# A change to a kernel

A Trainium2 kernel in Tile for eight cores. Each change is traced through the code before it is run; then its result is given, and at the end why.

## The inputs

From the reference program:

~~~python
D_MODEL = 1024
BATCH = 1
SEQ = 512
DEPTH = 2
N_MIXERS = 2
N_CONV = (DEPTH + 1) // 2
N_ATTN = DEPTH // 2
CONV_WIDTH = 31
N_HEADS = 16
HEAD_DIM = D_MODEL // N_HEADS
BLOCK_Q = 128
PEER_HEADS = 8
PEER_DQ = 256
PEER_DQH = PEER_DQ // 2
N_KEYS = 128
N_EXPERTS = N_KEYS * N_KEYS
PEER_TOPK = 16
PEER_CHUNK = 128
ADA_CHUNKS = 6
EPS = 1e-6
kernel_name = 'hybrid_conv_stickbreak_peer_adaln'
_drawn_inputs = setup_float32
def setup_float32(seed: int = 0) -> dict:
    key = jax.random.key(0)
    ks = jax.random.split(key, 24)
    D = D_MODEL
    n = jax.random.normal
    f = jnp.float32
    inv = D ** -0.5
    return {
        'x': n(ks[0], (BATCH, SEQ, D), f),
        'c': n(ks[1], (BATCH, D), f),
        'ada_w': n(ks[2], (DEPTH, D, ADA_CHUNKS * D), f) * (0.5 * inv),
        'ada_b': n(ks[3], (DEPTH, ADA_CHUNKS * D), f) * 0.01,
        'norm_mix_g': 1.0 + 0.02 * n(ks[4], (DEPTH, D), f),
        'norm_ffn_g': 1.0 + 0.02 * n(ks[5], (DEPTH, D), f),
        'cv_w_in': n(ks[6], (N_CONV, D, 2 * D), f) * inv,
        'cv_b_in': n(ks[7], (N_CONV, 2 * D), f) * 0.01,
        'cv_w_dw': n(ks[8], (N_CONV, CONV_WIDTH, D), f) * CONV_WIDTH ** -0.5,
        'cv_b_dw': n(ks[9], (N_CONV, D), f) * 0.01,
        'cv_ln_g': 1.0 + 0.02 * n(ks[10], (N_CONV, D), f),
        'cv_ln_b': n(ks[11], (N_CONV, D), f) * 0.01,
        'cv_w_out': n(ks[12], (N_CONV, D, D), f) * inv,
        'cv_b_out': n(ks[13], (N_CONV, D), f) * 0.01,
        'sb_w_qkv': n(ks[14], (N_ATTN, D, 3 * N_HEADS * HEAD_DIM), f) * inv,
        'sb_w_o': n(ks[15], (N_ATTN, N_HEADS * HEAD_DIM, D), f) * (N_HEADS * HEAD_DIM) ** -0.5,
        'pk_w_q': n(ks[16], (DEPTH, D, PEER_HEADS * PEER_DQ), f) * inv,
        'pk_keys': n(ks[17], (DEPTH, PEER_HEADS, 2, N_KEYS, PEER_DQH), f) * PEER_DQH ** -0.5,
        'pk_u': n(ks[18], (DEPTH, N_EXPERTS, D), f) * inv,
        'pk_v': n(ks[19], (DEPTH, N_EXPERTS, D), f),
        'final_g': 1.0 + 0.02 * n(ks[20], (D,), f),
    }
def setup_float32(seed=0):
    import zlib
    import numpy as np
    out = dict(_drawn_inputs(seed))
    spreads = {}
    factors = {'norm_mix_g': 2.736,
     'cv_b_in': 4.221,
     'cv_b_dw': 3.205,
     'cv_ln_g': 2.922,
     'cv_ln_b': 4.126,
     'cv_b_out': 3.014,
     'final_g': 2.939}
    for name, (base, spread) in spreads.items():
        noise = np.random.default_rng([zlib.crc32(name.encode()), seed]).standard_normal(out[name].shape)
        drawn = base * np.exp(spread * noise) if base else spread * noise
        out[name] = __import__('jax').numpy.asarray(drawn.astype(out[name].dtype))
    for name, factor in factors.items():
        out[name] = (out[name] * factor).astype(out[name].dtype)
    return out
def setup_inputs():
    return {k: jnp.asarray(v).astype(jnp.bfloat16) for k, v in setup_float32(0).items()}
~~~

## The kernel

This version passes the check below.

~~~python
from concourse import mybir
import concourse.bass as bass
BF = mybir.dt.bfloat16
F16 = mybir.dt.float16
F32 = mybir.dt.float32
I32 = mybir.dt.int32
ALU = mybir.AluOpType
ACTF = mybir.ActivationFunctionType
AX = mybir.AxisListType
ET = mybir.EngineType
S8 = ("core_a", "core_b", "hbm")
GROUPS = [list(range(8))]
EPS = 1e-6
NEG = -3.0e38
SYNC = mybir.DependencyInfo(mybir.DependencyClass.Sync, mybir.DependencyReason.DATA)
def input_shard_spec():
    return {
        "c": (None, S8),
        "ada_w": (None, S8, None),
        "cv_w_dw": (None, None, S8),
        "cv_b_dw": (None, S8),
        "pk_w_q": (None, None, S8),
        "pk_keys": (None, S8, None, None, None),
        "pk_u": (None, S8, None),
        "pk_v": (None, S8, None),
    }
def kernel(tc, ins, outs):
    nc = tc.nc
    out = outs[0]
    V, A, P, T, SP = nc.vector, nc.scalar, nc.gpsimd, nc.tensor, nc.sync
    pid = SP.partition_id()
    with (
        tc.sbuf_pool(name="c", bufs=1) as cp,
        tc.sbuf_pool(name="big", bufs=1) as big,
        tc.psum_pool(name="psum", bufs=8) as pp,
    ):
        def psum(dt=F32, n=None):
            return pp.tile([128, n or (512 if dt == F32 else 1024)], dt, name="ps", tag="ps")
        def exchange(dst, src, **kw):
            with tc.collective(replica_groups=GROUPS, shared_outs=[dst], sems=1) as cc:
                inc = cc.remote_dma_broadcast_einops(dst, src, remote_sem=cc.sems[0], **kw)
                cc.wait_inc(cc.sems[0], inc, acquire=[dst], expected_ns=2500)
        def bc(ap, shape, axis):
            return ap.unsqueeze(axis).to_broadcast(shape)
        flight = []
        def load(out_, in_, depth=2):
            i = SP.dma_start(out=out_, in_=in_)
            if len(flight) >= depth:
                tc.add_manual_dep(i.ins, flight[-depth].ins.name, SYNC, reason="bound the loads in flight")
            flight.append(i)
            return i
        vg = cp.tile([32, 128], BF, name="vg")
        vr = cp.tile([34, 128], BF, name="vr")
        vw = cp.tile([32, 128], BF, name="vw")
        cT = cp.tile([128, 1], BF, name="cT")
        def rows(ap):
            return ap.rearrange("(r q) -> r q", q=128)
        A.dma_start(out=cT[:], in_=ins["c"][0, :].rearrange("(p o) -> p o", o=1))
        A.dma_start(out=vw[0:31, :], in_=ins["cv_w_dw"][0])
        A.dma_start(out=vw[31:32, :], in_=ins["cv_b_dw"][0:1, :])
        csig = cp.tile([128, 1], F32, name="csig")
        adab = cp.tile([96, 128], BF, name="adab")
        with tc.manual_schedule(engines={ET.Activation}):
            A.activation(csig[:], cT[:], ACTF.Sigmoid)
            A.dma_start(out=adab[:], in_=ins["ada_b"].rearrange("l (r q) -> (l r) q", q=128))
            A.dma_start(out=vg[0:16, :], in_=ins["norm_mix_g"].rearrange("l (r q) -> (l r) q", q=128))
            A.dma_start(out=vg[16:32, :], in_=ins["norm_ffn_g"].rearrange("l (r q) -> (l r) q", q=128))
        ada = [big.tile([128, 6144], BF, name=f"ada{l}", offset=81920 + 12288 * l) for l in range(2)]
        def load_ada(l, *parts):
            for i in parts:
                load(ada[l][:, 1024 * i:1024 * i + 1024], ins["ada_w"][l, :, 1024 * i:1024 * i + 1024], depth=3)
        xt = [cp.tile([128, 2, 1024], BF, name=f"xt{h}", tag="ob", bufs=2) for h in range(2)]
        win = big.tile([128, 8, 256], BF, name="win", offset=24576)
        xs = [big.tile([32, 1024], BF, name=f"xs{h}", offset=28672 + 2048 * h) for h in range(2)]
        for h in range(2):
            for i in range(2):
                load(xt[h][:, i, :], ins["x"][0, 256 * h + 128 * i:256 * h + 128 * i + 128, :], depth=3)
            if h == 0:
                load_ada(0, 0, 1)
                SP.dma_start(out=vr[32:34, :], in_=ins["cv_b_in"][0].rearrange("(g q) -> g q", q=1024)[:, bass.ds(pid * 128, 128)])
                for g in (1, 0):
                    for k in (0, 4):
                        load(win[:, k:k + 4, 128 * g:128 * g + 128], ins["cv_w_in"][0, 128 * k:128 * k + 512, bass.ds(pid * 128 + 1024 * g, 128)].rearrange("(k p) f -> p k f", p=128), depth=3)
                for (r0, v) in ((0, ins["cv_ln_g"][0, :]), (8, ins["cv_ln_b"][0, :]), (16, ins["cv_b_out"][0, :]), (24, ins["final_g"][:])):
                    SP.dma_start(out=vr[r0:r0 + 8, :], in_=rows(v))
        load_ada(0, 2, 3, 4, 5)
        wo, wq, kn, nat, vt, UT = {}, {}, {}, {}, {}, {}
        RA, RB = 0, 32768
        def load_wo(m, src):
            wo[m] = big.tile([128, 8, 1024], BF, name=f"wo{m}", offset=65536)
            for k in range(8):
                load(wo[m][:, k, :], src[128 * k:128 * k + 128, :], depth=2 if m else 3)
        def load_routing(l):
            wq[l] = cp.tile([128, 8, 256], BF, name="wq")
            for k in (0, 4):
                load(wq[l][:, k:k + 4, :], ins["pk_w_q"][l, 128 * k:128 * k + 512, :].rearrange("(k p) f -> p k f", p=128))
            kn[l] = cp.tile([128, 2, 128], BF, name="kn")
            load(kn[l][:], ins["pk_keys"][l, 0].rearrange("c n d -> n c d"))
        def load_u(l, *tiles):
            for a in tiles:
                nat[l, a] = big.tile([128, 1024], BF, name=f"nat{l}{a}", offset=(RA if l else RB) + 2048 * a)
                load(nat[l, a][:], ins["pk_u"][l, 128 * a:128 * a + 128, :], depth=2 if l else 3)
        def load_v(l):
            for a in range(16):
                vt[l, a] = big.tile([128, 1024], BF, name=f"vt{l}{a}", offset=(RA if l else RB) + 2048 * a)
                load(vt[l, a][:], ins["pk_v"][l, 128 * a:128 * a + 128, :])
        for h in range(2):
            load(xs[h][:], ins["x"][0, bass.ds(pid * 32 + 256 * h, 32), :], depth=3)
        load_u(0, 0)
        load_wo(0, ins["cv_w_out"][0])
        load_u(0, 1, 2, 3, 4)
        load_routing(0)
        load_u(0, *range(5, 16))
        load_ada(1, *range(6))
        onesf = cp.tile([128, 128], F32, name="onesf")
        P.memset(onesf[:], 1.0)
        id16 = cp.tile([128, 128], F16, name="id16")
        P.affine_select(out=id16[:], in_=onesf[:], pattern=[[-1, 128]], compare_op=ALU.is_equal, fill=0.0, base=0, channel_multiplier=1)
        idb = cp.tile([128, 128], BF, name="idb")
        V.tensor_copy(idb[:], id16[:])
        mean16 = cp.tile([128, 128], F16, name="mean16")
        V.memset(mean16[:], 1.0 / 1024.0)
        meanb = cp.tile([128, 128], BF, name="meanb")
        V.memset(meanb[:], 1.0 / 1024.0)
        u = cp.tile([128, 544], F16, name="u")
        V.memset(u[:, 0:32], 0.0)
        ca = cp.tile([128, 1], F16, name="ca")
        va = cp.tile([128, 128], F32, name="va")
        vc = cp.tile([128, 34], F32, name="vc")
        vwc = cp.tile([128, 32], F32, name="vwc")
        gmix = [va[:, 8 * l:8 * l + 8] for l in range(2)]
        gffn = [va[:, 16 + 8 * l:24 + 8 * l] for l in range(2)]
        lng, lnb, bout, fing = vc[:, 0:8], vc[:, 8:16], vc[:, 16:24], vc[:, 24:32]
        bin0, bin1, wdw, bdw = vc[:, 32:33], vc[:, 33:34], vwc[:, 0:31], vwc[:, 31:32]
        SH = [128, 8, 32]
        def flat(ap):
            return ap.rearrange("p a b -> p (a b)")
        def rsqrt(y, v, n):
            t = cp.tile([128, n], F32, name=f"nt{n}", tag=f"nt{n}", bufs=2)
            w = cp.tile([128, n], F32, name=f"nw{n}", tag=f"nw{n}", bufs=2)
            V.tensor_scalar(out=y.bitcast(I32), in0=v.bitcast(I32), scalar1=-0.5, scalar2=1597463007.0, op0=ALU.mult, op1=ALU.add)
            V.tensor_tensor(out=t[:], in0=y, in1=y, op=ALU.mult)
            V.tensor_scalar(out=y, in0=y, scalar1=0.37480021, scalar2=None, op0=ALU.mult)
            V.tensor_tensor(out=t[:], in0=t[:], in1=v, op=ALU.mult)
            V.scalar_tensor_tensor(out=w[:], in0=t[:], scalar=-3.337006270686025, in1=t[:], op0=ALU.add, op1=ALU.mult)
            V.scalar_tensor_tensor(out=y, in0=w[:], scalar=5.005098142192727, in1=y, op0=ALU.add, op1=ALU.mult)
        M = [None, None]
        msums = {}
        def mod_sums(l, j0, j1, i0=None, i1=None):
            i0, i1 = (j0, j1) if i0 is None else (i0, i1)
            pm = psum()
            if (l, j0) not in msums:
                msums[l, j0] = cp.tile([128, 8 * (j1 - j0)], F32, name=f"ms{l}{j0}")
            for b in range(8 * i0, 8 * i1):
                T.matmul(pm[:, b:b + 1], ada[l][:, 128 * b:128 * b + 128], ca[:], start=b == 8 * i0, stop=True, skip_group_check=True)
            (V.tensor_copy if j0 else A.copy)(msums[l, j0][:, 8 * (i0 - j0):8 * (i1 - j0)], pm[:, 8 * i0:8 * i1])
        def mod_send(l, j0, j1):
            mg = cp.tile([128, 8, 8 * (j1 - j0)], F32, name=f"mg{l}{j0}", tag="mg")
            exchange(mg[:], msums[l, j0][:], repeat="R p j -> S p R j")
            msums[l, j0] = mg
        def mod_use(l, j0, j1):
            mg = msums[l, j0]
            if j0 == 0:
                M[l] = cp.tile([128, 6, 8], F32, name=f"m{l}")
            m = M[l][:, j0:j1, :]
            V.tensor_reduce(out=flat(m), in_=mg[:].rearrange("p r j -> p j r"), axis=AX.X, op=ALU.add)
            V.tensor_tensor(out=flat(m), in0=flat(m), in1=va[:, 32 + 48 * l + 8 * j0:32 + 48 * l + 8 * j1], op=ALU.add)
            for (j, g) in ((1, gmix[l]), (4, gffn[l])):
                if j0 <= j < j1:
                    V.scalar_tensor_tensor(out=M[l][:, j, :], in0=M[l][:, j, :], scalar=1.0, in1=g, op0=ALU.add, op1=ALU.mult)
        def mod(l, name):
            return M[l][:, ("b1", "a1", "g1", "b2", "a2", "g2").index(name), :]
        kT = {}
        def transpose_keys(l):
            kT[l] = cp.tile([128, 2, 128], BF, name="kT")
            ps = psum(BF)
            for c in range(2):
                T.transpose(ps[:, 128 * c:128 * c + 128], kn[l][:, c, :], idb[:])
            V.tensor_copy(flat(kT[l][:]), ps[:, 0:256])
        def transpose_u(l, *tiles):
            for a in tiles:
                UT[l, a] = big.tile([128, 1024], BF, name=f"UT{l}{a}", offset=(RB if l else RA) + 2048 * a)
                ps = psum(BF)
                for c in range(8):
                    T.transpose(ps[:, 128 * c:128 * c + 128], nat[l, a][:, 128 * c:128 * c + 128], idb[:])
                eng = V.tensor_copy if a in ((0, 1, 3, 4, 9, 11, 13, 15) if l else (2, 5, 8)) else A.copy
                eng(UT[l, a][:], ps[:])
        def rstd_of(h, sqb):
            pv = psum()
            for k in range(8):
                T.matmul(pv[:, 0:32], meanb[:], sqb[:, k, :], start=k == 0, stop=k == 7)
            ve = cp.tile([128, 32], F32, name=f"ve{h}")
            V.tensor_scalar(out=ve[:], in0=pv[:, 0:32], scalar1=EPS, scalar2=None, op0=ALU.add)
            rs = cp.tile([128, 32], F32, name=f"rs{h}")
            rsqrt(rs[:], ve[:], 32)
            return rs
        xres = [cp.tile(SH, F32, name=f"xres{h}") for h in range(2)]
        sqx = [cp.tile(SH, BF, name=f"sqx{h}") for h in range(2)]
        xa = [cp.tile(SH, F32, name=f"xa{h}") for h in range(2)]
        hall = [None, None]
        def residual(h, pz, g, j0, j1, square=None):
            n = j1 - j0
            d = cp.tile([128, 8, 32], F32, name=f"dres{h}")
            V.tensor_tensor(out=d[:, j0:j1, :], in0=pz[:, 0:32 * n].rearrange("p (a b) -> p a b", b=32), in1=bc(g[:, j0:j1], [128, n, 32], 2), op=ALU.mult)
            V.tensor_tensor(out=xres[h][:, j0:j1, :], in0=xres[h][:, j0:j1, :], in1=d[:, j0:j1, :], op=ALU.add)
            if square is A:
                A.activation(flat(sqx[h][:, j0:j1, :]), flat(xres[h][:, j0:j1, :]), ACTF.Square)
            else:
                V.tensor_tensor(out=sqx[h][:, j0:j1, :], in0=xres[h][:, j0:j1, :], in1=xres[h][:, j0:j1, :], op=ALU.mult)
        def project_residual(h, src, w, g1, square=None):
            pj = psum()
            for j in range(8):
                for k in range(8):
                    T.matmul(pj[:, 32 * j:32 * j + 32], w[:, k, 128 * j:128 * j + 128], src[:, k, :], start=k == 0, stop=k == 7)
            residual(h, pj, g1, 0, 8, square)
        def normed_gather(h, a, b, mid=None):
            V.tensor_tensor(out=xa[h][:], in0=xres[h][:], in1=bc(a, SH, 2), op=ALU.mult)
            if mid:
                mid()
            r = rstd_of(h, sqx[h])
            V.tensor_tensor(out=xa[h][:], in0=xa[h][:], in1=bc(r[:], SH, 1), op=ALU.mult)
            hm = cp.tile(SH, F16, name=f"hm{h}")
            V.tensor_tensor(out=hm[:], in0=xa[h][:], in1=bc(b, SH, 2), op=ALU.add)
            t = cp.tile([128, 8, 256], F16, name=f"hall{h}")
            exchange(t[:], flat(hm[:]), repeat="R p f -> S p R f")
            v = t[:].rearrange("p r (c t) -> p r c t", t=32)
            hall[h] = lambda c: v[:, :, c, :]
        ssq = cp.tile([128, 4], F32, name="ssq")
        rst = cp.tile([128, 4], F32, name="rst")
        xn = [cp.tile([128, 2, 1024], F16, name=f"xn{h}", tag="oa", bufs=2) for h in range(2)]
        xT = [big.tile([128, 8, 256], F16, name=f"xT{h}", offset=16384 + 4096 * h) for h in range(2)]
        diag = big.tile([128, 31, 128], BF, name="diag", offset=106496)
        gb = cp.tile([128, 8], F32, name="gb")
        def conv_norm(h):
            junk = [cp.tile([128, 1024], F16, name="junk", tag="gs", bufs=2) for _ in range(2)]
            s = ssq[:, 2 * h:2 * h + 2]
            A.activation(junk[0][:], xt[h][:, 0, :], ACTF.Square, accum_out=s[:, 0:1])
            V.tensor_tensor_reduce(out=junk[1][:], in0=xt[h][:, 1, :], in1=xt[h][:, 1, :], scale=1.0, scalar=0.0, op0=ALU.mult, op1=ALU.add, accum_out=s[:, 1:2])
        def conv_rstd(h):
            s = ssq[:, 2 * h:2 * h + 2]
            V.tensor_scalar(out=s, in0=s, scalar1=1.0 / 1024.0, scalar2=EPS, op0=ALU.mult, op1=ALU.add)
            r = rst[:, 2 * h:2 * h + 2]
            rsqrt(r, s, 2)
        def conv_scale(h):
            r = rst[:, 2 * h:2 * h + 2]
            for i in range(2):
                V.tensor_scalar(out=xn[h][:, i, :], in0=xt[h][:, i, :], scalar1=r[:, i:i + 1], scalar2=None, op0=ALU.mult)
        xp = {}
        def conv_transpose(h):
            for (c0, c1) in ((0, 4), (4, 7), (7, 8)):
                ps = psum(F16)
                xp[h, c0] = ps
                for c in range(c0, c1):
                    for i in range(2):
                        T.transpose(ps[:, 256 * (c - c0) + 128 * i:256 * (c - c0) + 128 * i + 128], xn[h][:, i, 128 * c:128 * c + 128], id16[:])
        def conv_modulate(h):
            for (c0, c1) in ((4, 7), (0, 4), (7, 8)):
                for c in range(c0, c1):
                    a1, b1 = mod(0, "a1"), mod(0, "b1")
                    pslice = xp[h, c0][:, 256 * (c - c0):256 * (c - c0) + 256]
                    if c0 == 4:
                        A.activation(xT[h][:, c, :], pslice, ACTF.Identity, bias=b1[:, c:c + 1], scale=a1[:, c:c + 1])
                    else:
                        V.tensor_scalar(out=xT[h][:, c, :], in0=pslice, scalar1=a1[:, c:c + 1], scalar2=b1[:, c:c + 1], op0=ALU.mult, op1=ALU.add)
        def conv_in(h, mid=None):
            pga = psum()
            for g in (1, 0):
                if g == 0 and mid:
                    mid()
                for n1, k in enumerate((0, 4, 1, 5, 2, 3, 6, 7)):
                    T.matmul(pga[:, 256 * g:256 * g + 256], win[:, k, 128 * g:128 * g + 128], xT[h][:, k, :], start=n1 == 0, stop=n1 == 7)
            sg = cp.tile([128, 256], F32, name=f"dres{h}")
            A.activation(sg[:], pga[:, 256:512], ACTF.Sigmoid, bias=bin1)
            V.scalar_tensor_tensor(out=u[:, 32 + 256 * h:288 + 256 * h], in0=pga[:, 0:256], scalar=bin0, in1=sg[:], op0=ALU.add, op1=ALU.mult)
        cvr = {}
        dw = {}
        def conv_dw(h, k0=0, k1=31):
            if k0 == 0:
                dw[h] = psum()
            pc = dw[h]
            for k in range(k0, k1):
                T.matmul(pc[:, 0:256], diag[:, k, :], u[:, 256 * h + 2 + k:256 * h + 258 + k], start=k == 0, stop=k == 30)
            if k1 < 31:
                return
            cvs = cp.tile([128, 256], F16, name=f"cvs{h}")
            A.activation(cvs[:], pc[:, 0:256], ACTF.Identity, bias=bdw)
            cvr[h] = cp.tile(SH, F16, name=f"cvr{h}")
            exchange(cvr[h][:], cvs[:].rearrange("p (s t) -> p s t", t=32), rearrange="R p S f -> S p R f")
        xsT = {}
        def conv_residual_in(h):
            ps = psum(BF)
            xsT[h] = ps
            for k in range(8):
                T.transpose(ps[:, 32 * k:32 * k + 32], xs[h][:, 128 * k:128 * k + 128], idb[0:32, 0:32])
        def conv_residual_add(h):
            ps = xsT[h]
            V.tensor_tensor(out=xres[h][:], in0=ps[:, 0:256].rearrange("p (a b) -> p a b", b=32), in1=bc(gb[:], SH, 2), op=ALU.add)
        xc, yh = {}, {}
        def conv_ln_mean(h):
            pmu = psum()
            for k in range(8):
                T.matmul(pmu[:, 0:32], mean16[:], cvr[h][:, k, :], start=k == 0, stop=k == 7)
            xc[h] = xa[h]
            V.tensor_tensor(out=xc[h][:], in0=cvr[h][:], in1=bc(pmu[:, 0:32], SH, 1), op=ALU.subtract)
            A.activation(flat(sqx[h][:]), flat(xc[h][:]), ACTF.Square)
            V.tensor_tensor(out=xc[h][:], in0=xc[h][:], in1=bc(lng, SH, 2), op=ALU.mult)
        def conv_ln_norm(h):
            rs = rstd_of(h, sqx[h])
            V.tensor_tensor(out=xc[h][:], in0=xc[h][:], in1=bc(rs[:], SH, 1), op=ALU.mult)
        def conv_ln_act(h):
            V.tensor_tensor(out=xc[h][:], in0=xc[h][:], in1=bc(lnb, SH, 2), op=ALU.add)
            ysg = cp.tile(SH, F32, name=f"dres{h}")
            A.activation(flat(ysg[:]), flat(xc[h][:]), ACTF.Sigmoid)
            yh[h] = cp.tile(SH, F16, name=f"hm{h}")
            V.tensor_tensor(out=yh[h][:], in0=xc[h][:], in1=ysg[:], op=ALU.mult)
        iota7 = cp.tile([128, 128], I32, name="iota7")
        code = cp.tile([128, 2, 69], I32, name="code")
        iotan = cp.tile([128, 128, 16], F16, name="iotan")
        nones = cp.tile([128, 128], F16, name="nones")
        ntri = cp.tile([128, 128], F16, name="ntri")
        cmask = cp.tile([128, 128], F16, name="cmask")
        nmask = cp.tile([128, 128], F16, name="nmask")
        def late_constants():
            P.iota(iota7[:], pattern=[[1, 128]], base=0, channel_multiplier=0)
            P.iota(code[:, :, 0:32], pattern=[[0, 2], [16, 2], [1, 16]], base=0, channel_multiplier=0)
            P.iota(code[:, :, 32:47], pattern=[[0, 2], [16, 3], [1, 5]], base=32, channel_multiplier=0)
            P.iota(code[:, :, 47:69], pattern=[[0, 2], [16, 11], [1, 2]], base=80, channel_multiplier=0)
            for g in range(4):
                P.iota(iotan[:, 32 * g:32 * g + 32, :], pattern=[[1, 32], [0, 16]], base=32 * g, channel_multiplier=0, allow_small_or_imprecise_dtypes=True)
            P.memset(nones[:], -1.0)
            P.affine_select(out=ntri[:], in_=nones[:], pattern=[[-1, 128]], compare_op=ALU.is_ge, fill=0.0, base=0, channel_multiplier=1)
            P.affine_select(out=cmask[:], in_=onesf[:], pattern=[[1, 128]], compare_op=ALU.is_gt, fill=0.0, base=0, channel_multiplier=-1)
            P.tensor_scalar(out=nmask[:], in0=cmask[:], scalar1=1.0, scalar2=60000.0, op0=ALU.subtract, op1=ALU.mult)
        sk, tops, best, rt, RT, onehot, act, gr, yr = {}, {}, {}, {}, {}, {}, {}, {}, {}
        def scores(l, h, fill):
            pq = psum()
            for c in range(2):
                for k in range(8):
                    T.matmul(pq[:, 256 * c:256 * c + 256], wq[l][:, k, 128 * c:128 * c + 128], hall[h](k), start=k == 0, stop=k == 7)
            qT = cp.tile([128, 2, 256], F16, name=f"qT{h}")
            A.copy(flat(qT[:]), pq[:])
            fill()
            sk[h] = cp.tile([128, 4, 128], F32, name=f"sk{h}")
            pss = psum()
            for i in range(2):
                for c in range(2):
                    T.matmul(pss[:, 256 * i + 128 * c:256 * i + 128 * c + 128], qT[:, c, 128 * i:128 * i + 128], kT[l][:, c, :], start=True, stop=True)
            V.scalar_tensor_tensor(
                out=sk[h][:].bitcast(I32), in0=pss[:].rearrange("p (a b) -> p a b", b=128).bitcast(I32), scalar=-128,
                in1=bc(iota7[:], [128, 4, 128], 1), op0=ALU.bitwise_and, op1=ALU.bitwise_or)
        def choose(l, h):
            tops = cp.tile([128, 2, 2, 16], F32, name=f"tops{h}")
            tv = tops[:].rearrange("p i c k -> p (i c) k")
            for i in range(4):
                V.max(tv[:, i, 0:8], sk[h][:, i, :])
            for i in range(4):
                V.match_replace(out=sk[h][:, i, :], in_to_replace=tv[:, i, 0:8], in_values=sk[h][:, i, :], imm_value=NEG)
            for i in range(4):
                V.max(tv[:, i, 8:16], sk[h][:, i, :])
            cand = cp.tile([128, 2, 69], F32, name=f"cand{h}")
            for (i0, ni, nj, s0) in ((0, 2, 16, 0), (2, 3, 5, 32), (5, 11, 2, 47)):
                shp = [128, 2, ni, nj]
                V.tensor_tensor(
                    out=cand[:, :, s0:s0 + ni * nj].rearrange("p h (i j) -> p h i j", j=nj),
                    in0=bc(tops[:, :, 0, i0:i0 + ni], shp, 3), in1=bc(tops[:, :, 1, 0:nj], shp, 2), op=ALU.add)
            V.scalar_tensor_tensor(out=cand[:].bitcast(I32), in0=cand[:].bitcast(I32), scalar=-256, in1=code[:], op0=ALU.bitwise_and, op1=ALU.bitwise_or)
            best = cp.tile([128, 2, 16], F32, name=f"best{h}")
            ti = cp.tile([128, 2, 2, 16], I32, name=f"ti{h}")
            tif = cp.tile([128, 2, 2, 16], F16, name=f"tif{h}")
            for i in range(2):
                V.max(best[:, i, 0:8], cand[:, i, :])
            V.tensor_scalar(out=ti[:], in0=tops[:].bitcast(I32), scalar1=127, scalar2=None, op0=ALU.bitwise_and)
            for i in range(2):
                V.match_replace(out=cand[:, i, :], in_to_replace=best[:, i, 0:8], in_values=cand[:, i, :], imm_value=NEG)
            V.tensor_copy(tif[:], ti[:])
            for i in range(2):
                V.max(best[:, i, 8:16], cand[:, i, :])
            rt[h] = cp.tile([128, 3, 32], F16, name=f"rt{h}")
            df = cp.tile([128, 2, 16], F32, name=f"df{h}")
            V.tensor_tensor(out=df[:], in0=best[:], in1=best[:, :, 0:1].to_broadcast([128, 2, 16]), op=ALU.subtract)
            ex = cp.tile([128, 2, 16], F32, name=f"ex{h}")
            A.activation(flat(ex[:]), flat(df[:]), ACTF.Exp)
            rk = cp.tile([128, 2, 32], I32, name=f"rk{h}")
            bi = flat(best[:]).bitcast(I32)
            V.tensor_scalar(out=rk[:, 0, :], in0=bi, scalar1=4, scalar2=15, op0=ALU.logical_shift_right, op1=ALU.bitwise_and)
            V.tensor_scalar(out=rk[:, 1, :], in0=bi, scalar1=15, scalar2=None, op0=ALU.bitwise_and)
            rkf = cp.tile([128, 2, 32], F16, name=f"rkf{h}")
            V.tensor_copy(rkf[:], rk[:])
            shp = [128, 2, 16, 16]
            ohr = [cp.tile(shp, F16, name=f"ohr{c}") for c in range(2)]
            for c in range(2):
                V.tensor_tensor(out=ohr[c][:], in0=bc(rkf[:, c, :].rearrange("p (h k) -> p h k", k=16), shp, 2), in1=bc(iotan[:, 0:16, :], shp, 1), op=ALU.is_equal)
            for c in range(2):
                V.tensor_tensor(out=ohr[c][:], in0=ohr[c][:], in1=bc(tif[:, :, c, :], shp, 3), op=ALU.mult)
            zs = cp.tile([128, 2], F32, name=f"zs{h}")
            V.tensor_reduce(out=zs[:], in_=ex[:], axis=AX.X, op=ALU.add)
            for c in range(2):
                with nc.allow_low_precision(reason="sum of one nonzero integer below 128"):
                    V.tensor_reduce(out=rt[h][:, 1 + c, :].rearrange("p (h k) -> p h k", k=16), in_=ohr[c][:].rearrange("p h r k -> p h k r"), axis=AX.X, op=ALU.add)
            rz = cp.tile([128, 2], F32, name=f"rz{h}")
            V.reciprocal(rz[:], zs[:])
            V.tensor_tensor(out=rt[h][:, 0, :].rearrange("p (a b) -> p a b", b=16), in0=ex[:], in1=bc(rz[:], [128, 2, 16], 2), op=ALU.mult)
        def send_choices(l, h):
            pr = psum(F16)
            for v in range(3):
                for i in range(2):
                    T.transpose(pr[0:16, 0:768].rearrange("p (s v t) -> p s v t", v=3, t=32)[:, 4 * i:4 * i + 4, v, :], rt[h][:, v, 16 * i:16 * i + 16], id16[:])
            rs16 = cp.tile([16, 8, 96], F16, name="rs16")
            V.tensor_copy(flat(rs16[:]), pr[0:16, 0:768])
            RT[h] = cp.tile([128, 96], F16, name=f"RT{h}")
            exchange(RT[h][:], rs16[:], rearrange="R k S f -> S (R k) f")
        def onehots(l, h):
            gate, i1v, i2v = RT[h][:, 0:32], RT[h][:, 32:64], RT[h][:, 64:96]
            i1i = cp.tile([128, 2, 32], I32, name="i1i")
            ob = [cp.tile([128, 128, 16], F16, name="ob", tag="ob", bufs=2) for _ in range(2)]
            shp = [128, 128, 16]
            V.tensor_copy(i1i[:, 0, :], i1v)
            V.tensor_tensor(out=ob[0][:], in0=iotan[:], in1=bc(i2v[:, 0:16], shp, 1), op=ALU.is_equal)
            V.tensor_scalar(out=i1i[:, 1, :], in0=i1i[:, 0, :], scalar1=7, scalar2=None, op0=ALU.bitwise_and)
            V.tensor_scalar(out=i1i[:, 0, :], in0=i1i[:, 0, :], scalar1=3, scalar2=None, op0=ALU.logical_shift_right)
            i1f = cp.tile([128, 2, 32], F16, name="i1f")
            V.tensor_copy(i1f[:], i1i[:])
            ohi = cp.tile([128, 16, 32], F16, name="ohi")
            olo = cp.tile([128, 8, 32], F16, name="olo")
            for (t, n, c) in ((ohi, 16, 0), (olo, 8, 1)):
                s4 = [128, n, 2, 16]
                V.tensor_tensor(out=t[:].rearrange("p n (q t) -> p n q t", t=16), in0=bc(iotan[:, 0:n, :], s4, 2), in1=bc(i1f[:, c, :].rearrange("p (q t) -> p q t", t=16), s4, 1), op=ALU.is_equal)
            V.tensor_tensor(out=olo[:], in0=olo[:], in1=bc(gate, [128, 8, 32], 1), op=ALU.mult)
            for p in range(2):
                if p:
                    V.tensor_tensor(out=ob[p][:], in0=iotan[:], in1=bc(i2v[:, 16:32], shp, 1), op=ALU.is_equal)
                oa = cp.tile(shp, F16, name="oa", tag="oa", bufs=2)
                s4 = [128, 16, 8, 16]
                V.tensor_tensor(
                    out=oa[:].rearrange("p (h l) t -> p h l t", l=8),
                    in0=bc(ohi[:, :, 16 * p:16 * p + 16], s4, 2), in1=bc(olo[:, :, 16 * p:16 * p + 16], s4, 1), op=ALU.mult)
                onehot[h, p] = (ob[p], oa)
        def gates(l, h, p):
            ob, oa = onehot[h, p]
            gs = cp.tile([128, 8, 16, 16], F16, name="gs", tag="gs", bufs=2)
            gsv = gs[:].rearrange("p r i t -> p (r i) t")
            for q4 in range(4):
                pgm = psum()
                for tt in range(4):
                    t = 4 * q4 + tt
                    T.matmul(pgm[:, 128 * tt:128 * tt + 128], ob[:, :, t], oa[:, :, t], start=True, stop=True)
                A.copy(gsv[:, :, 4 * q4:4 * q4 + 4], pgm[:].rearrange("p (t i) -> p i t", i=128))
            if p == 0:
                gr[h] = big.tile([128, 2, 8, 16, 16], F16, name=f"gr{l}{h}", offset=98304 + 8192 * h)
            exchange(gr[h][:, p].rearrange("p r i t -> p r (i t)"), gs[:].rearrange("p r i t -> p r (i t)"), rearrange="R p S f -> S p R f")
        def expert_in(l, h, p):
            if p == 0:
                act[h] = big.tile([128, 16, 256], F16, name=f"act{l}{h}", offset=81920 + 8192 * h)
            pu = psum()
            for b in range(2):
                for c in range(8):
                    T.matmul(pu[:, 256 * b:256 * b + 256], UT[l, 2 * p + b][:, 128 * c:128 * c + 128], hall[h](c), start=c == 0, stop=c == 7)
            A.activation(flat(act[h][:, 2 * p:2 * p + 2, :]), pu[:], ACTF.Gelu)
        def weigh(l, h):
            for a in range(0, 16, 2):
                for b in range(2):
                    av = act[h][:, a + b, :].rearrange("p (s q t) -> p s q t", q=2, t=16)
                    V.tensor_tensor(out=av, in0=av, in1=gr[h][:, :, :, a + b, :].rearrange("p q s t -> p s q t"), op=ALU.mult)
        def expert_out(l, h, j, n, last):
            yp = yr[h, "out"] if (h, "out") in yr else None
            if yp is None:
                yp = cp.tile([128, 8, 4, 32], F16, name="yp", tag=f"yp{h}")
                yr[h, "out"], yr[h, "j0"] = yp, j
            j0 = yr[h, "j0"]
            pv = psum()
            for b in range(n):
                for a in range(16):
                    T.matmul(pv[:, 256 * b:256 * b + 256], vt[l, a][:, 128 * (j + b):128 * (j + b) + 128], act[h][:, a, :], start=a == 0, stop=a == 15)
            eng = A.copy if j in ((0, 2, 6) if h == 0 else (2, 3, 6, 7)) else V.tensor_copy
            eng(yp[:, :, j - j0:j - j0 + n, :].rearrange("p s j t -> p j s t"), pv[:, 0:256 * n].rearrange("p (j s t) -> p j s t", s=8, t=32))
            if last:
                m = j + n - j0
                t = cp.tile([128, 8, 32 * m], F16, name=f"yr{h}", tag=f"yr{h}", bufs=2)
                exchange(t[:], yp[:, :, 0:m, :].rearrange("p s j t -> p s (j t)"), rearrange="R p S f -> S p R f")
                yr[h, "in", j0] = (t, m)
                del yr[h, "out"]
        def reduce_out(l, h, j0):
            t, m = yr[h, "in", j0]
            pz = psum()
            for r in range(8):
                T.matmul(pz[:, 0:32 * m], id16[:], t[:, r, :], start=r == 0, stop=r == 7)
            residual(h, pz, mod(l, "g2"), j0, j0 + m)
        qk, vv, zt, spt, et = {}, {}, {}, {}, {}
        wqkv = cp.tile([128, 8, 384], BF, name="wqkv")
        attn_off = [98304]
        def attn_tile(cols, name):
            t = big.tile([128, cols], F16, name=name, offset=attn_off[0])
            attn_off[0] += 2 * cols
            return t
        def attn_qkv(h):
            pq = psum()
            for s in range(2):
                for k in range(8):
                    T.matmul(pq[:, 256 * s:256 * s + 256], wqkv[:, k, 128 * s:128 * s + 128], hall[h](k), start=k == 0, stop=k == 7)
            qk[h] = attn_tile(512, f"qk{h}")
            A.mul(qk[h][:, 0:256], pq[:, 0:256], 0.125)
            V.tensor_copy(qk[h][:, 256:512], pq[:, 256:512])
            pv = psum()
            for k in range(8):
                T.matmul(pv[:, 0:256], wqkv[:, k, 256:384], hall[h](k), start=k == 0, stop=k == 7)
            vT = cp.tile([128, 256], F16, name="vT")
            A.copy(vT[:], pv[:, 0:256])
            pt = psum(F16)
            for i in range(2):
                T.transpose(pt[:, 128 * i:128 * i + 128], vT[:, 128 * i:128 * i + 128], id16[:])
            vv[h] = attn_tile(256, f"vv{h}")
            V.tensor_copy(vv[h][:], pt[:, 0:256])
        def blocks(h):
            own = [(2 * h, 0, 256, 0), (2 * h + 1, 256, 128, 128)]
            return [own] if h == 0 else [[(0, 0, 256, 0), (1, 256, 256, 0)], own]
        def attn_scores(h, hd):
            lo = 64 * hd
            for b, bl in enumerate(blocks(h)):
                z = psum()
                zt[h, hd, b] = z
                w = bl[-1][1] + bl[-1][2]
                for (s, c0, n, t0) in bl:
                    T.matmul(z[:, c0:c0 + n], qk[s // 2][lo:lo + 64, 256 + 128 * (s % 2):384 + 128 * (s % 2)], qk[h][lo:lo + 64, t0:t0 + n], start=c0 == 0, stop=True, skip_group_check=True)
                sp = attn_tile(w, f"sp{h}{hd}{b}")
                spt[h, hd, b] = sp
                A.activation(sp[:], z[:, 0:w], ACTF.Softplus)
                if w == 384:
                    dg = sp[:].rearrange("p (a b) -> p a b", b=128)[:, 0:3:2, :]
                    V.tensor_tensor(out=dg, in0=dg, in1=bc(cmask[:], [128, 2, 128], 1), op=ALU.mult)
        def attn_sums(h, hd):
            flatb = [(b, x) for b, bl in enumerate(blocks(h)) for x in bl]
            for n1, (b, (s, c0, n, t0)) in enumerate(flatb):
                z = zt[h, hd, b]
                own = s >= 2 * h
                if own:
                    T.matmul(z[:, c0:c0 + 128], id16[:], nmask[:], start=False, stop=False, skip_group_check=True)
                for (b2, (s2, c2, n2, t2)) in flatb[n1:]:
                    T.matmul(z[:, c0 + t2 - t0:c0 + n], (ntri if s2 == s else nones)[:], spt[h, hd, b2][:, c2:c2 + n2], start=False, stop=s2 == 2 * h + 1, skip_group_check=True)
            for b, bl in enumerate(blocks(h)):
                w = bl[-1][1] + bl[-1][2]
                e = attn_tile(w, f"e{h}{hd}{b}")
                et[h, hd, b] = e
                A.activation(e[:], zt[h, hd, b][:, 0:w], ACTF.Exp)
        orr = {}
        def attn_values(h):
            oT = cp.tile([128, 256], F16, name=f"cvs{h}")
            for hd in range(2):
                lo = 64 * hd
                po = psum()
                flatb = [(b, x) for b, bl in enumerate(blocks(h)) for x in bl]
                for n1, (b, (s, c0, n, t0)) in enumerate(flatb):
                    T.matmul(po[lo:lo + 64, t0:256], vv[s // 2][:, 128 * (s % 2) + lo:128 * (s % 2) + lo + 64], et[h, hd, b][:, c0:c0 + n], start=n1 == 0, stop=n1 == len(flatb) - 1, skip_group_check=True)
                V.tensor_copy(oT[lo:lo + 64, :], po[lo:lo + 64, 0:256])
            orr[h] = cp.tile(SH, F16, name=f"cvr{h}")
            exchange(orr[h][:], oT[:].rearrange("p (s t) -> p s t", t=32), rearrange="R p S f -> S p R f")
        rfin = {}
        def output_rstd(h):
            V.tensor_tensor(out=xa[h][:], in0=xres[h][:], in1=bc(fing, SH, 2), op=ALU.mult)
            rfin[h] = rstd_of(h, sqx[h])
        def output(h):
            r = rfin[h]
            fo = cp.tile(SH, BF, name=f"hm{h}")
            V.tensor_tensor(out=fo[:], in0=xa[h][:], in1=bc(r[:], SH, 1), op=ALU.mult)
            pf = psum(BF)
            for k in range(8):
                T.transpose(pf[0:32, 128 * k:128 * k + 128], fo[:, k, :], idb[:])
            os_ = cp.tile([32, 1024], BF, name=f"os{h}", tag="gs", bufs=2)
            V.tensor_copy(os_[:], pf[0:32, :])
            oall = big.tile([32, 8, 1024], BF, name=f"oall{h}", offset=32768 if h else 65536)
            exchange(oall[:], os_[:], repeat="R p f -> S p R f")
            SP.dma_start(out=out[0, 256 * h:256 * h + 256, :].rearrange("(r p) d -> p r d", p=32), in_=oall[:])
        def warm(n):
            ps = psum()
            for _ in range(n):
                T.matmul(ps[:, 0:128], mean16[:], mean16[:], start=True, stop=True)
        with tc.manual_schedule(engines={ET.PE}):
            with tc.manual_schedule(engines={ET.Activation, ET.DVE, ET.Pool}):
                V.tensor_tensor(out=ca[:], in0=csig[:], in1=cT[:], op=ALU.mult)
                ps = psum(BF)
                T.transpose(ps[:, 0:32], vw[:], idb[0:32, 0:32])
                V.tensor_copy(vwc[:], ps[:, 0:32])
                conv_norm(0)
                mod_sums(0, 0, 2)
                mod_send(0, 0, 2)
                ps = psum(BF)
                T.transpose(ps[:, 0:32], vg[:], idb[0:32, 0:32])
                T.transpose(ps[:, 32:128], adab[:], idb[0:96, 0:96])
                A.copy(va[:], ps[:, 0:128])
                warm(12)
                conv_rstd(0)
                conv_scale(0)
                conv_transpose(0)
                for k in range(15, 31, 4):
                    P.tensor_tensor(out=diag[:, k:k + 4, :], in0=bc(idb[:], [128, 4, 128], 1), in1=bc(wdw[:, k:k + 4], [128, 4, 128], 2), op=ALU.mult)
                ps = psum(BF)
                T.transpose(ps[:, 0:34], vr[:], idb[0:34, 0:34])
                warm(8)
                mod_use(0, 0, 2)
                conv_modulate(0)
                V.tensor_copy(vc[:], ps[:, 0:34])
                for k in range(15):
                    V.tensor_scalar(out=diag[:, k, :], in0=idb[:], scalar1=wdw[:, k:k + 1], scalar2=None, op0=ALU.mult)
                conv_in(0)
                conv_norm(1)
                conv_rstd(1)
                conv_scale(1)
                conv_dw(0)
                late_constants()
                conv_transpose(1)
                conv_modulate(1)
                mod_sums(0, 2, 6)
                mod_send(0, 2, 6)
                conv_residual_in(0)
                conv_ln_mean(0)
                conv_in(1, lambda: conv_ln_norm(0))
                transpose_u(0, 0)
                conv_ln_act(0)
                conv_dw(1, 0, 10)
                mod_use(0, 2, 6)
                V.tensor_tensor(out=gb[:], in0=bout, in1=mod(0, "g1"), op=ALU.mult)
                conv_residual_add(0)
                project_residual(0, yh[0], wo[0], mod(0, "g1"), A)
                normed_gather(0, mod(0, "a2"), mod(0, "b2"), lambda: conv_dw(1, 10, 21))
                conv_dw(1, 21, 31)
            conv_residual_in(1)
            conv_residual_add(1)
            transpose_keys(0)
            transpose_u(0, 1, 2, 3, 4, 5, 6)
            def peer_start(l, hooks):
                scores(l, 0, lambda: expert_in(l, 0, 0))
                if 3 not in hooks or l:
                    choose(l, 0)
                for p in range(6):
                    if p:
                        expert_in(l, 0, p)
                    if p in hooks:
                        hooks[p]()
            def peer_front(l):
                expert_in(l, 0, 6)
                if l == 0:
                    mod_sums(1, 0, 6, 2, 4)
                send_choices(l, 0)
                onehots(l, 0)
                expert_in(l, 0, 7)
                if l == 0:
                    mod_sums(1, 0, 6, 4, 6)
                scores(l, 1, lambda: expert_in(l, 1, 0))
                choose(l, 1)
                if l == 0:
                    mod_send(1, 0, 6)
                    mod_use(1, 0, 6)
                expert_in(l, 1, 1)
                gates(l, 0, 0)
                expert_in(l, 1, 2)
                gates(l, 0, 1)
                expert_in(l, 1, 3)
                expert_in(l, 1, 4)
                send_choices(l, 1)
                weigh(l, 0)
                onehots(l, 1)
                for p in range(5, 8):
                    expert_in(l, 1, p)
            def peer_out_a(l):
                expert_out(l, 0, 0, 2, False)
                gates(l, 1, 0)
                expert_out(l, 0, 2, 2, True)
                gates(l, 1, 1)
                expert_out(l, 0, 4, 2, False)
                weigh(l, 1)
                expert_out(l, 0, 6, 2, True)
            def hook0():
                conv_ln_mean(1)
                transpose_u(0, 7)
            def hook1():
                conv_ln_norm(1)
                conv_ln_act(1)
                transpose_u(0, 8, 9)
            def hook2():
                project_residual(1, yh[1], wo[0], mod(0, "g1"))
                transpose_u(0, 10, 11)
            def hook3():
                normed_gather(1, mod(0, "a2"), mod(0, "b2"))
                choose(0, 0)
                transpose_u(0, 12, 13)
            with tc.manual_schedule(engines={ET.DVE}):
                peer_start(0, {0: hook0, 1: hook1, 2: hook2, 3: hook3, 4: lambda: transpose_u(0, 14, 15), 5: lambda: mod_sums(1, 0, 6, 0, 2)})
            load_v(0)
            for k in range(3):
                load(wqkv[:, :, 128 * k:128 * k + 128], ins["sb_w_qkv"][0, :, bass.ds(pid * 128 + 1024 * k, 128)].rearrange("(k p) f -> p k f", p=128))
            load_wo(1, ins["sb_w_o"][0])
            with tc.manual_schedule(engines={ET.DVE}):
                peer_front(0)
            load_routing(1)
            load_u(1, *range(16))
            peer_out_a(0)
            expert_out(0, 1, 0, 2, False)
            reduce_out(0, 0, 0)
            reduce_out(0, 0, 4)
            expert_out(0, 1, 2, 1, False)
            normed_gather(0, mod(1, "a1"), mod(1, "b1"))
            expert_out(0, 1, 3, 1, True)
            expert_out(0, 1, 4, 2, False)
            attn_qkv(0)
            attn_scores(0, 0)
            attn_scores(0, 1)
            expert_out(0, 1, 6, 2, True)
            attn_sums(0, 0)
            attn_sums(0, 1)
            reduce_out(0, 1, 0)
            transpose_keys(1)
            transpose_u(1, 0)
            attn_values(0)
            transpose_u(1, 1, 2)
            reduce_out(0, 1, 4)
            transpose_u(1, 3, 4)
            normed_gather(1, mod(1, "a1"), mod(1, "b1"))
            transpose_u(1, 5)
            project_residual(0, orr[0], wo[1], mod(1, "g1"))
            transpose_u(1, 6, 7, 8)
            normed_gather(0, mod(1, "a2"), mod(1, "b2"))
            transpose_u(1, 9, 10, 11, 12)
            attn_qkv(1)
            attn_scores(1, 0)
            attn_scores(1, 1)
            transpose_u(1, 13, 14, 15)
            load_v(1)
            def finish_attention():
                project_residual(1, orr[1], wo[1], mod(1, "g1"))
            def both_sums():
                attn_sums(1, 0)
                attn_sums(1, 1)
            peer_start(1, {0: both_sums, 2: lambda: attn_values(1), 4: finish_attention})
            normed_gather(1, mod(1, "a2"), mod(1, "b2"))
            with tc.manual_schedule(engines={ET.DVE}):
                peer_front(1)
            peer_out_a(1)
            expert_out(1, 1, 0, 2, True)
            reduce_out(1, 0, 0)
            expert_out(1, 1, 2, 2, True)
            reduce_out(1, 0, 4)
            expert_out(1, 1, 4, 1, False)
            output_rstd(0)
            expert_out(1, 1, 5, 1, True)
            output(0)
            reduce_out(1, 1, 0)
            expert_out(1, 1, 6, 2, True)
            reduce_out(1, 1, 2)
            reduce_out(1, 1, 4)
            reduce_out(1, 1, 6)
            output_rstd(1)
            output(1)
~~~

## The check

Each version is built for the chip and then run in the instruction-level simulator with its race detector on. The run must end, and the outputs must be finite and agree with the reference within bounds. A version can fail by a data race, a semaphore race, a deadlock, NaN or inf, wrong values, a read of memory that it has not written, or a refusal by the build. The simulator fills memory that was never written with NaN and refuses most reads of bytes that still belong to an earlier tile. Tile gives a tile its slot at its first write; tiles of one tag take their slots in the order in which the code first writes them, while other ready work may be reordered; a deadlock over slots is found when the kernel is built.

## Change 1, to the kernel above

~~~diff
--- before.py
+++ after.py
@@ -39,6 +39,10 @@
         def exchange(dst, src, **kw):
             with tc.collective(replica_groups=GROUPS, shared_outs=[dst], sems=1) as cc:
                 inc = cc.remote_dma_broadcast_einops(dst, src, remote_sem=cc.sems[0], **kw)
+                cc.wait_inc(cc.sems[0], inc, acquire=[dst], expected_ns=2500)
+        def reduce_exchange(dst, src, pattern):
+            with tc.collective(replica_groups=GROUPS, shared_ins=[src], shared_outs=[dst], sems=1) as cc:
+                inc = cc.remote_dma_broadcast_einops(dst, src, remote_sem=cc.sems[0], reduce=pattern, op=ALU.add)
                 cc.wait_inc(cc.sems[0], inc, acquire=[dst], expected_ns=2500)
         def bc(ap, shape, axis):
             return ap.unsqueeze(axis).to_broadcast(shape)
@@ -475,16 +479,13 @@
             eng(yp[:, :, j - j0:j - j0 + n, :].rearrange("p s j t -> p j s t"), pv[:, 0:256 * n].rearrange("p (j s t) -> p j s t", s=8, t=32))
             if last:
                 m = j + n - j0
-                t = cp.tile([128, 8, 32 * m], F16, name=f"yr{h}", tag=f"yr{h}", bufs=2)
-                exchange(t[:], yp[:, :, 0:m, :].rearrange("p s j t -> p s (j t)"), rearrange="R p S f -> S p R f")
+                t = cp.tile([128, 32 * m], F16, name=f"yr{h}", tag=f"yr{h}", bufs=2)
+                reduce_exchange(t[:], yp[:, :, 0:m, :].rearrange("p s j t -> p s (j t)"), "R p S f -> S p f")
                 yr[h, "in", j0] = (t, m)
                 del yr[h, "out"]
         def reduce_out(l, h, j0):
             t, m = yr[h, "in", j0]
-            pz = psum()
-            for r in range(8):
-                T.matmul(pz[:, 0:32 * m], id16[:], t[:, r, :], start=r == 0, stop=r == 7)
-            residual(h, pz, mod(l, "g2"), j0, j0 + m)
+            residual(h, t, mod(l, "g2"), j0, j0 + m)
         qk, vv, zt, spt, et = {}, {}, {}, {}, {}
         wqkv = cp.tile([128, 8, 384], BF, name="wqkv")
         attn_off = [98304]
~~~

### Trace

1. The diff, hunk by hunk.
 - Hunk 1 adds `reduce_exchange`. It opens a collective with `shared_ins=[src]`, which `exchange` never passes. It calls `cc.remote_dma_broadcast_einops` with `reduce=pattern, op=ALU.add` in place of `rearrange=` or `repeat=`. It uses one semaphore, `cc.sems[0]`.
 - Hunk 2a shrinks `t`, tag `yr{h}`, from [128, 8, 32m] to [128, 32m] F16, two slots per tag. The pattern becomes "R p S f -> S p f".
 - Hunk 2b removes eight identity matmuls and one `psum()` tile from `reduce_out`, and hands `t` to `residual` as `pz`.

2. Shapes at the receiver. The first trip is `expert_out(0, 0, 2, 2, True)`: j0 = 0, j = 2, n = 2, so m = 4. The source `yp[:, :, 0:4, :]` is viewed as [128, 8, 128] and `t` is [128, 128]. A middle trip is `expert_out(0, 1, 3, 1, True)`: j0 = 0, j = 3, m = 4. The last is `expert_out(1, 1, 6, 2, True)`: j0 = 6, m = 2, `t` is [128, 64]. With R = 8 and S = 8, "R p S f" gives each core p × f, which equals `t`. The letters are consistent, and the intended sum over R is the one the removed matmuls formed.

3. Is `t` legal in `residual`? It reads `pz[:, 0:32 * n]`, with n = m, as [128, n, 32]. `t` is SBUF F16 with exactly 32m columns, and the other input is `bc(g[:, j0:j1], ...)` in F32 from SBUF. Both start at partition 0, so the Trainium skill's two-input quadrant hazard on VectorE does not arise. The output `d` is F32 in SBUF. This consumer is sound.

4. Do slots of `yr{h}` lock up? In the last layer h = 1 writes tiles for j0 = 0, 2, 4, 6. The third, at `expert_out(1, 1, 5, 1, True)`, needs the slot of j0 = 0. That slot is freed by the multiply in `reduce_out(1, 1, 0)`, which stands later in the code. The multiply now runs on DVE, outside a manual DVE block at that point, and depends on the first tile's arrival, not on the third tile. PE's manual order loses an entry and gains none, so no cycle follows. The fourth needs j0 = 2, freed by `reduce_out(1, 1, 2)`, also independent of it.

5. Does the removed PSUM tile carry a wait? The old `pz` ordered PE against DVE only inside `reduce_out`. Its reader is now ordered by `cc.wait_inc(..., acquire=[dst])`. Removing a tile from the eight-slot `ps` rotation shortens the sequence without adding a holder.

6. Space. `t` falls from 256m to 32m F16 elements per partition. Growth is negative.

7. How is the sum carried out? The operation is a remote broadcast DMA: in every printed use each core R sends its `src`, and receiver S gets either all of each sender's source ("R p f -> S p R f"), a slice per sender ("R p S f -> S p R f") or rows placed by sender ("S (R k) f"). In all of them R survives on the right side, so every sender has its own destination bytes. In "R p S f -> S p f" R vanishes: eight senders would name the same 32m columns of `t`. Only an add performed by the transfer at the destination, or by a pull and add at the receiver, could make that meaningful.

8. Case of accumulation at the destination. The Trainium skill's DMA page says an accumulate reads its destination and writes later, with nothing holding the bytes, so another accumulate's write landing in between is lost. The only wait printed is the final `cc.wait_inc(cc.sems[0], inc, ...)`, after all senders; nothing orders one sender's add behind another's. That would be a race.

9. In that case, what does the first add read? `t` is created by `cp.tile(...)` and its first named write is the transfer itself. No memset precedes it. The first add would read unwritten bytes, or on a later use of the slot the previous sums. No printed line closes this either.

10. Case of a pull with the add inside the call. `shared_ins=[src]` hints at peers reading `yp`. Yet the call is still named a broadcast from `src` to `dst`, and no accumulator tile or vector add is printed. The same page ties per-element accumulate to GpSimd's software descriptors, so even a supported form needs a particular issuing engine. Nothing printed selects one.

11. Does the builder take the operands at all? The printed uses establish two layout keywords, `repeat` and `rearrange`; `reduce` and `op` occur nowhere else, nor does `shared_ins`. The deciding signature is left out. What the lines do show is a broadcast primitive asked for a many-to-one result: eight sources onto one destination view that lacks the sender axis. A routine that places each sender's piece has no place for R, and an unknown keyword stops the trace of the kernel at once, in `expert_out(0, 0, 2, 2, True)`.

12. Precision. If a sum did run, its result over eight partials would be stored in F16 rather than in F32 PSUM. That error is small beside the bf16 weights and would probably stay in bounds; it is not the leading risk.

13. Weighing. Consumer shapes, slots and space hold. The new transfer is the fault: a reducing form of a broadcast, with no lane per sender, no cleared destination and no order among adders. A refusal while the kernel is built comes before any simulated access, so it ranks first. Should the call be accepted, the unordered adds into `t`, and then the read of unwritten `t`, come next. The forecast is a build refusal, with real uncertainty because the call's signature is not printed.

Verdict before the run: the build refuses it (chance of passing: 9 in 100).

### Result

The version failed with a data race.

~~~text
concourse.bass_interp.WorkerRaceCondition: Worker process crashed during simulation: 1 (exit code 1), 2 (exit code 1), 3 (exit code 1), 4 (exit code 1), 5 (exit code 1), 6 (exit code 1), 7 (exit code 1), 8 (exit code 1)
Worker 1 raised bass_rust.RaceCondition: Multi-core race on yp_1928: prior op issued by core 1, current op issued by core 0 (detected on core 0)
WRITE(yp_1928) without proper synchronization with prior op READ(yp_1795) that updates collective_4_88 to 24, but this WRITE only waited on collective_4_88 >= 16.
Prior Instruction I-1897 :  PL RemoteDMABroadcastHostgenTriggerAnt wait:S[monotonic_255]>=R[Pool_monotonic_255_cnt] out=[dt.float16@yr0_1894_set:[[128, 128], [1, 128]]] in=[dt.float16@yp_1795_set:[[1024, 128], [1, 1024]]] contiguous_bytes=256 remote_sem=105 remote_sem_name=collective_4_88 local_sem_update=SyncUpdate(sync_type='semaphore', id=122, ant_name='DMAHOSTGEN1_88', update_mode='sem-add-imm', update_value=16, update_reg=None) src_stride_d=256 src_stride_i=262144 src_stride_j=0 dst_stride_s=0 dst_stride_i=262144 dst_stride_j=0 dim_i=128 dim_j=1 dst_shared=False cce=1 cce_dtype=7 replica_ [cut]
Current Instruction I-2012 : ACT TensorCopy wait:S[Activation_88]>=70 out=[dt.float16@yp_1928_set+64:[[1024, 128], [32, 2], [128, 8], [1, 32]]] in=[dt.float32@ps_1979_set:[[512, 128], [1, 512]]]  update:S[Activation_88]++1 layer=timed_kernel
Prior Instruction Traceback:
File "kernel.py", line 696, in kernel
peer_out_a(0)
File "kernel.py", line 667, in peer_out_a
expert_out(l, 0, 2, 2, True)
File "kernel.py", line 483, in expert_out
reduce_exchange(t[:], yp[:, :, 0:m, :].rearrange("p s j t -> p s (j t)"), "R p S f -> S p f")
File "kernel.py", line 45, in reduce_exchange
inc = cc.remote_dma_broadcast_einops(dst, src, remote_sem=cc.sems[0], reduce=pattern, op=ALU.add)
~~~

## Trying a fix

With `reduce=` each core pulls from its peers' `yp`, and `remote_sem` counts the peers' 64 of reads. Core 1's read of core 0's `yp_1795` takes `collective_4_88` to 24: 8 above 16, likely an earlier exchange's total. The racing ACT write goes to `yp_1928`, +64 elements, two blocks of 32: the copy of `expert_out(0, 0, 6, 2, True)`, j - j0 = 2. Tag `yp0` has one slot, so it rewrites bytes peers still read. The prior instruction's line is cut. The change's `acquire=[dst]` guards only `t`, which this core's own pull fills. The repair must hold later writes of `src` for the count. `acquire_for_writing=[src]` does so for both values of h; a second `yp` slot would only postpone the reuse. The helper is the one reducing call.

~~~diff
--- before.py
+++ after.py
@@ -44,5 +44,5 @@
             with tc.collective(replica_groups=GROUPS, shared_ins=[src], shared_outs=[dst], sems=1) as cc:
                 inc = cc.remote_dma_broadcast_einops(dst, src, remote_sem=cc.sems[0], reduce=pattern, op=ALU.add)
-                cc.wait_inc(cc.sems[0], inc, acquire=[dst], expected_ns=2500)
+                cc.wait_inc(cc.sems[0], inc, acquire_for_writing=[src], expected_ns=2500)
         def bc(ap, shape, axis):
             return ap.unsqueeze(axis).to_broadcast(shape)
~~~

Every rewrite of `yp` now waits for all the peers' pulls, and readers of `t` wait for this core's own transfer through its local semaphore. No cycle appears: a pull needs only the first filling of each peer's `yp`. No space is added. The main risk is `shared_outs=[dst]`, which stays although no peer writes `t`: a build rule may want it acquired. The F16 result of the sum of eight partials is a small risk. A pass is more likely than not. Chance of passing: 77 in 100.

The patched version passed the check.

The run confirms that holding later writes of `yp` for the count closes the race, and that the build accepts `shared_outs=[dst]` with no acquire of `t`; nothing was run on a chip. This cures the fault and keeps the pull. The origin of the 16 stays an inference. "a pull needs only the first filling" is false: each group's pull needs that group's filling.

## Why change 1 failed

The rule comes from the tools' settled behaviour: a source that peers pull from with `reduce=` may be rewritten only after its full read count, and a wait declared only on the destination does not by itself hold a writer of the source. Before the change `exchange` used `rearrange=`, a push, so only the owning core read its `yp`, and one slot was enough.

On a chip the fault could also do harm, though no run shows it: no printed line keeps core 0's copy behind a lagging core's pull, which would then sum the next group's values.

The trace in hindsight. Step 10 came closest: "`shared_ins=[src]` hints at peers reading `yp`". It then dropped the pull because no accumulator was printed, and asked nothing about when `yp` may be rewritten. Step 4 ran the slots of `yr{h}` but no step ran `tag=f"yp{h}"`; following the group with j0 = 4 into its one slot would have shown the overwrite.

Step 7 has eight senders naming the same columns of `t`, though it also left a pull open; steps 8 and 9 followed the case of adds at the destination. The transfer is a pull, so neither the unordered adds nor the read of unwritten `t` exists; the patched version keeps the same call and passed. Step 5's claim that `cc.wait_inc(..., acquire=[dst])` orders the reader is too strong: that count tells of the peers' reads of `yp`, and the arrival of `t` is told by this core's own transfer. Step 11's refusal was inferred from keywords seen nowhere else; the build accepted them. Step 13 rests on these steps, so the faults it names in the transfer, its ranking and the verdict are false as well. Its statement that the slots hold is true of `yr{h}` but not of the one slot of `yp{h}`. Step 10's doubt about the engine also falls: I-1897 is issued from PL. Steps 2, 3, 4 and 6 hold on recount.

To carry over. When a push between cores becomes a `reduce=` pull, treat the source as read by the peers: find the next write to that source's slot and check that it waits for the peers' full read count, not only that readers of the destination do.
